# A change to a kernel

A Trainium2 kernel in raw Bass. Each change is traced through the code before it is run; then its result is given, and at the end why.

## The inputs

From the reference program:

~~~python
D_MODEL = 1024
BATCH = 1
SEQ = 512
DEPTH = 1
GRID_W = 64
CTX_LEN = 256
RET_HEADS = 8
RET_QK_DIM = 64
RET_V_DIM = 128
RET_QK_WIDTH = RET_HEADS * RET_QK_DIM
RET_V_WIDTH = RET_HEADS * RET_V_DIM
CHUNK = 128
ROPE_BASE = 10000.0
FOURIER_GROUPS = 4
FOURIER_GROUP_DIM = 128
FOURIER_WIDTH = FOURIER_GROUPS * FOURIER_GROUP_DIM
Q_OFF = 0
K_OFF = Q_OFF + RET_QK_WIDTH
V_OFF = K_OFF + RET_QK_WIDTH
G_OFF = V_OFF + RET_V_WIDTH
F_OFF = G_OFF + RET_V_WIDTH
IN_COLS = F_OFF + FOURIER_WIDTH
N_BRANCHES = 2
FFN_DIM = 2816
CONV_W = 3
N_MOD = 6
EPS = 1e-6
A_GROUPS = 8
A_WIDTH = 1024
A_GROUP_DIM = A_WIDTH // A_GROUPS
N_HEADS = 16
N_KV_HEADS = 4
HEAD_DIM = 64
B_WIDTH = N_HEADS * HEAD_DIM
KV_WIDTH = N_KV_HEADS * HEAD_DIM
WINDOW = 128
BLOCK = 128
N_EXPERTS = 16
CAPACITY_FACTOR = 2
D_EXPERT = 2048
OFF_U = 0
OFF_VA = OFF_U + A_WIDTH
OFF_Q = OFF_VA + A_WIDTH
OFF_K = OFF_Q + B_WIDTH
OFF_VB = OFF_K + KV_WIDTH
OFF_GATE = OFF_VB + KV_WIDTH
_drawn_inputs = setup_inputs
def setup_inputs(seed=0):
    out = dict(first_inputs(seed))
    for name, value in second_inputs(seed + 1).items():
        if name != "x":
            out[name + "_2"] = value
    return out
def setup_inputs(seed=0):
    import zlib
    import numpy as np
    out = dict(_drawn_inputs(seed))
    spreads = {}
    factors = {'b_mod': 4.787,
     'norm1_w': 4.223,
     'b_branch_gate': 8.0,
     'norm2_w': 3.28,
     'conv_b': 8.0,
     'ctx_2': 8.0,
     'c_ctx_2': 6.144,
     'b_ada_2': 5.752,
     'norm1_g_2': 8.0,
     'b_merge_gate_2': 8.0,
     'gmlp_ln_g_2': 8.0,
     'gmlp_ln_b_2': 8.0,
     'b_spatial_2': 8.0,
     'attn_sink_2': 8.0,
     'w_proj_b_2': 3.289,
     'norm2_g_2': 8.0}
    for name, (base, spread) in spreads.items():
        noise = np.random.default_rng([zlib.crc32(name.encode()), seed]).standard_normal(out[name].shape)
        drawn = base * np.exp(spread * noise) if base else spread * noise
        out[name] = __import__('jax').numpy.asarray(drawn.astype(out[name].dtype))
    for name, factor in factors.items():
        out[name] = (out[name] * factor).astype(out[name].dtype)
    return out
~~~

## The kernel

This version passes the check below. Parts that the changes do not touch are left out, as marked.

~~~python
from contextlib import ExitStack
import numpy as np
import concourse.bass as bass
from concourse import mybir
F32 = mybir.dt.float32
F32R = mybir.dt.float32r
ALU = mybir.AluOpType
ACT = mybir.ActivationFunctionType
AX = mybir.AxisListType
P = 128
D = 1024
KT = D // P
L = 512
TT = L // P
LC = 256
CT = LC // P
SLOTS = 6
RAW = 3
HIGH = 3
ESLOTS = 8
SLOT = 4096
# ... lines 22 to 60 left out
class Banks:
    def __init__(self):
        self.tiles, self.where, self.units = [], {}, []
    def add(self, name, by, width=1):
        if width == 2 and len(self.units) % 2:
            self.units.append(None)
        i = len(self.tiles)
        assert name not in self.where, name
        nth = sum(1 for t in self.tiles if t[1] == by) + 1
        self.tiles.append((name, by, len(self.units), nth, width))
        self.where[name] = i
        self.units += [i] * width
    def bank(self, name):
        return self.tiles[self.where[name]][2] % 8
    def before(self, name):
        _, _, u, _, w = self.tiles[self.where[name]]
        need = {}
        for v in range(u, u + w):
            for back in range(v - 8, -1, -8):
                if self.units[back] is not None:
                    _, by, _, nth, _ = self.tiles[self.units[back]]
                    need[by] = max(need.get(by, 0), nth)
                    break
# ... lines 84 to 91 stand in the diff
        b.add((tag, "wide"), "D")
    def mod_step(tag, c):
        if c:
            b.add((tag, "T", c - 1), "D")
        if c < PE_MODS:
            b.add((tag, c), "A")
    def merge(tag):
        for i, (kind, part, nq) in enumerate(MERGE):
            for n in range(4):
# ... lines 101 to 120 stand in the diff
        for t in range(TT):
            b.add(("v", hh, t), "D")
            if (hh, t) == (1, 1):
# ... lines 124 to 172 left out
    for hh in range(2):
# ... lines 174 to 198 left out
        for hh in range(2):
# ... lines 200 to 206 left out
def build_two_blocks(nc, x, c, ctx, c_ctx, w_mod, b_mod, norm1_w, w_in, ret_decay_f, ret_decay_b,
# ... lines 208 to 215 left out
    with es:
# ... lines 217 to 222 left out
        slots, slots_r = zip(*(two_types(f"weights{i}", SLOT) for i in range(SLOTS)))
        hT, hT_r = two_types("hT", KT, L)
        arena, arena_r = two_types("arena", AW)
        xT = sb("xT", KT, L)
        cst = sb("cst", NCONST)
        mean_ones = sb("mean_ones", P + 1)
        cols = sb("cols", 4, P)
        mod_cols, mod_cols2 = sb("mod_cols", 48, 2), sb("mod_cols2", 48, 2)
        scale_a = sb("scale_a", 3, KT)
# ... lines 232 to 250 left out
        def slot(i, k):
            return slots[i % SLOTS][:, :].rearrange("p (k n) -> p k n", k=k)
        names = """landed0 landed1 landed2 landed3 landed4 landed5 landed6 landed7 chunk_free tile_full freed_a freed_d consts_in
            vecs_in conv_in bcast_in dve_chain pool_chain ones_ready silu_ready mods_ready high_ready low_ready
            loads_turn merged_high merged_low branch_high branch_low act_high act_low h_plain
            h_rounded h4_ready sq_ready sum_ready quarter_high final_ready root_ready ctx_squared x_squared g_quarter recip_ready scaled h_ready rope_cos rope_in q_ready kw_ready
            decay_ready qdec_ready dist_in table_in table_arg table_exp table_ready o_square g_ready
            merged_ready conv_mid gelu_ready act_ready ln_ready ln_stats ln_root ya_ready exp_done
# ... lines 259 to 265 stand in the diff
        def tile(name):
            w = banks.tiles[banks.where[name]][4]
            k = banks.bank(name)
            return ps[:, k * 512:k * 512 + 512 * w]
# ... lines 270 to 277 left out
            last.then_inc(S["tile_full"], 1)
        def wait_full(eng, name):
            eng.wait_ge(S["tile_full"], banks.where[name] + 1)
            return tile(name)
        evacuated = {"A": 0, "D": 0}
        def free(name, by, last):
            _, b, _, nth, _ = banks.tiles[banks.where[name]]
            evacuated[by] += 1
            assert b == by and nth == evacuated[by], name
            if last is None:
                nc.vector.sem_inc(FREED[by], 1)
            else:
                last.then_inc(FREED[by], 1)
        def wait_freed(eng, name):
            _, by, _, nth, _ = banks.tiles[banks.where[name]]
            eng.wait_ge(FREED[by], nth)
# ... lines 294 to 296 left out
        chunk_at = {}
# ... lines 298 to 300 left out
        early = {"x": (3, x[0].rearrange("(t p) d -> p t d", p=P)),
                 ("mod1", 2): (5, kmaj(w_mod[0], 1024, 1536)),
                 "ctx": (4, ctx[0].rearrange("(t p) d -> p t d", p=P))}
        def mod1(i):
            chunk(("mod1", i), kmaj(w_mod[0], 512 * i, 512 * i + 512))
        def in1(i):
# ... lines 307 to 314 stand in the diff
        in1(6)
        mod1(5)
        for i, (kind, part, nq) in enumerate(MERGE):
# ... lines 318 to 322 left out
        def mod2(i):
# ... lines 324 to 348 left out
        order = {n: name for name, n in chunk_at.items()}
# ... lines 350 to 357 left out
        def landed(eng, name):
            if name in early:
                eng.wait_ge(S[f"landed{early[name][0]}"], 16)
                return early[name][0]
            n = chunk_at[name]
            if on_gpsimd_queue(name):
                loads = sum(on_gpsimd_queue(order[m]) for m in range(n % RAW, n + 1, RAW))
                eng.wait_ge(S[f"mod_landed{n % RAW}"], 16 * loads)
                return n % RAW
            loads = sum(queued_parts(m) for m in range(n % RAW, n + 1, RAW))
            eng.wait_ge(S[f"landed{n % RAW}"], 16 * loads)
            return n % RAW
# ... lines 370 to 373 left out
        def high_slot(i):
            return HIGH + i % 2
        def next_splits(issued, name):
            n = chunk_at[name]
            ahead = [i for i, m in enumerate(split) if m > n][:1]
            upto = ahead[0] + 1 if ahead and split[ahead[0]] <= n + 2 else len([m for m in split if m <= n])
            todo = range(issued[0], upto)
# ... lines 381 to 387 stand in the diff
                     ("in2", 6): ("vc2", 1)}
        for i in range(12):
            last_tile["mod1", i], last_tile["mod2", i] = ("mod1", i), ("mod2", i)
# ... lines 391 to 397 left out
            last_tile["up", j] = ("up", j, 3)
        def summed_mods(tag, c):
            return c - PE_MODS + 1 + (12 - PE_MODS if tag == "mod2" else 0)
        def wait_spent(sp, n):
            if order[n][0] in ("mod1", "mod2") and order[n][1] >= PE_MODS:
                sp.wait_ge(S["mod_summed"], summed_mods(*order[n]))
            elif order[n] in last_tile:
                sp.wait_ge(S["tile_full"], banks.where[last_tile[order[n]]] + 1)
            else:
                sp.wait_ge(S["chunk_free"], order[n][1] + 1)
# ... lines 408 to 420 left out
        TOKEN_ROOTS = {"n1": 1, "nc": 2, "nc2": 3}
        ctx_sums = small[:, 56:58]
        unused = at(0, TT, D)
        def squares(m, k):
            return at(4096 + 512 * k, L) if norm_tags[m] == "nf1" else sq8[:, k, :]
# ... lines 426 to 432 stand in the diff
        def m_sb(tag, c):
            return m_sbs[2 if tag == "mod2" else 1 if c >= 4 else 0][:, c % 2, :]
        h_high = slots_r[SLOTS - 1][:, :].rearrange("p (k n) -> p k n", k=KT)
        h_low = hT_r
        h_parts = (lambda k, a, b: h_high[:, k, a:b], lambda k, a, b: h_low[:, k, a:b])
        hc = at(10240, KT, LC)
        hc_highs = [at(0, 4, LC, rounded=True), at(9216, 4, LC, rounded=True)]
        hc_low = at(10240, KT, LC, rounded=True)
        hc_parts = (lambda k, a, b: hc_highs[k // 4][:, k % 4, a:b], lambda k, a, b: hc_low[:, k, a:b])
        obuf = at(0, 10, L)
        v1 = at(5120, TT, D)
        rope_cs = at(5120, 2, L)
        raw = at(6144, 2, L)
        rcos = at(7168, 2, L)
        rsin = at(8192, 2, L)
        kc = at(12288, CT, 512)
# ... lines 449 to 546 left out
        def _(sp):
            sp.dma_start(cst[:, :], consts).then_inc(S["consts_in"], 16)
            def early_load(name):
                i, src = early[name]
                k, w = src.shape[1], src.shape[2]
                sp.dma_start(slots[i][:, 0:k * w].rearrange("p (k n) -> p k n", k=k), src).then_inc(S[f"landed{i}"], 16)
            early_load("x")
            for n in range(NCH):
                if on_scalar_queue(order[n]) or on_gpsimd_queue(order[n]):
                    continue
                if n >= RAW:
# ... lines 558 to 564 stand in the diff
                        sp.dma_start(slots[sl][:, o:o + k * w].rearrange("p (k n) -> p k n", k=k),
                                     part).then_inc(S[f"landed{sl}"], 16)
                        o += k * w
                else:
# ... lines 569 to 577 stand in the diff
                    sp.dma_start(small[:, 24:40], attn_sink_2[0].partition_broadcast(P)).then_inc(S["bcast_in"], 16)
            def load(it, m):
                e, step = 2 * it + m % 2, m // 2 % STEPS
# ... lines 581 to 585 left out
                sp.dma_start(eslots[m % ESLOTS][:, :], src).then_inc(S[f"landed{m % ESLOTS}"], 16)
            sp.wait_ge(S["tile_full"], banks.where["m2", "proj", "b", 1, 3] + 1)
            load(0, SLOTS)
            for n in range(NCH - RAW, NCH):
                wait_spent(sp, n)
                load(0, n % RAW)
            for i in sorted(range(len(split) - 2, len(split)), key=high_slot):
                wait_spent(sp, split[i])
# ... lines 594 to 596 left out
            for j in range(STEPS):
                for r in range(2):
                    if r == 0:
                        sp.wait_ge(S["half_free"], 2 * j + 2)
                    else:
                        sp.wait_ge(S["chunk_free"], LOOP_FREE + 2 * j + 2)
                    for e in range(2):
                        src = w_exp_up_2[0, e, 256 * j:256 * j + 256, :].rearrange("(p r) n -> p r n", r=2)
                        sp.dma_start(eslots[2 * j + e][:, r * DE:(r + 1) * DE], src[:, r, :]).then_inc(
                            S[f"landed{2 * j + e}"], 16)
            for it in range(PAIRS):
                for m in range(2 * ESLOTS if it == 0 else 0, PAIR_CHUNKS - ESLOTS * (it == PAIRS - 1)):
                    sp.wait_ge(S["chunk_free"], LOOP_FREE + it * PAIR_CHUNKS + m - ESLOTS + 1)
                    load(it, m)
            for j in range(STEPS):
                sp.wait_ge(S["chunk_free"], LOOP_FREE + PAIRS * PAIR_CHUNKS - 2 * ESLOTS + 2 * j + 2)
                n = 4 if j == STEPS - 1 else 2
                for i in range(n):
                    for e in range(2):
                        sl, w = 2 * j + e, SLOT // n
# ... lines 617 to 619 left out
                        sp.dma_start(eslots[sl][:, i * w:(i + 1) * w], src[:, i * w:(i + 1) * w]).then_inc(done, 16)
            for t in range(TT - 1):
                sp.wait_ge(S["out_ready"], 2 * t + 2)
                sp.dma_start(out[0, t * P:(t + 1) * P, :], out_sb[:, t, :]).then_inc(S["stored"], 16)
            for hh in range(2):
                sp.wait_ge(S["out_ready"], 2 * TT - 1 + hh)
                sp.dma_start(out[0, L - P:L, hh * 512:(hh + 1) * 512],
                             out_sb[:, TT - 1, hh * 512:(hh + 1) * 512]).then_inc(S["stored"], 16)
            sp.wait_ge(S["stored"], 16 * (TT + 1))
        @block.tensor
        def _(pe):
# ... lines 631 to 637 stand in the diff
                return (slots[landed(pe, cname)][:, 0:kt * 512].rearrange("p (k n) -> p k n", k=kt),)
            def product(t, w, x, k, kt, w_range, x_range, w_first, kw=None):
                pairs = [(0, 0), (0, 1), (1, 0)] if len(w) == 2 else [(0, 0)]
                for n, (i, j) in enumerate(pairs):
# ... lines 642 to 645 left out
            def feature_tiles(cname, tnames, src, kt=KT, width=512, c0=0, between=None):
                w = parts_of(cname, kt)
                for n, tn in enumerate(tnames):
                    t = claim(pe, tn)[:, 0:width]
                    for k in range(kt):
                        last = product(t, w, src, k, kt, (c0 + n * P, c0 + n * P + P), (0, width), True)
                        if between and k == kt // 2:
                            between()
                    fill(tn, last)
            def first_tiles(cname, tnames, x, sem, ready, kt=KT, between=None):
                w = parts_of(cname, kt)
                ts = [claim(pe, tn) for tn in tnames]
                for k in range(kt):
                    pe.wait_ge(S[sem], ready + k + 1)
                    for n, t in enumerate(ts):
                        last = product(t, w, x, k, kt, (n * P, n * P + P), (0, L), True)
                        if k == kt - 1:
# ... lines 663 to 668 stand in the diff
                    o = claim(pe, tn)[:, 0:width]
                    for k in range(KT):
                        last = product(o, w, src, k, KT, (c0, c0 + width), (t * P, t * P + P), False)
                    fill(tn, last)
            def turn(name, parts):
                t = claim(pe, name)
                for o, src in parts:
                    rows = src.shape[0]
                    last = pe.transpose(t[:, o:o + rows], src, ident[0:rows, 0:rows])
                fill(name, last)
# ... lines 679 to 696 left out
            def spread(m, tag, width):
                pe.wait_ge(S["recip_ready"], m + 1)
                t = claim(pe, (tag, "wide"))
                for j in range(width // P):
                    last = pe.matmul(t[:, j * P:(j + 1) * P], recip[:, j:j + 1].broadcast_to([P, P]), ident,
                                     start=True, stop=True)
                fill((tag, "wide"), last)
            def mod_turn(tag, c):
                if c >= PE_MODS:
                    pe.wait_ge(S["mod_summed"], summed_mods(tag, c))
                    t = claim(pe, (tag, "T", c))
                    for j in range(4):
                        last = pe.matmul(t[:, j:j + 1], m_sb(tag, c)[:, j * P:(j + 1) * P], const("one"),
                                         start=True, stop=True)
                    fill((tag, "T", c), last)
                    return
                wait_freed(pe, (tag, c))
                t = claim(pe, (tag, "T", c))
                for j in range(4):
                    last = pe.matmul(t[:, 2 * j:2 * j + 2], m_sb(tag, c)[:, j * P:(j + 1) * P],
# ... lines 717 to 729 stand in the diff
                fill((tag, c), last)
            def merge(tag):
                ready = 0 if tag == "m1" else FG + KT
                for i, (kind, part, nq) in enumerate(MERGE):
# ... lines 734 to 737 left out
                    else:
                        p = "ab".index(part)
                        high, low = (h_high, h_low)[p], branch_lows[tag][p]
                        x = (lambda k, a, b, v=high: v[:, k, a:b], lambda k, a, b, v=low: v[:, k, a:b])
                        kt = branches[tag][p][1]
# ... lines 743 to 766 left out
            def out_proj(tag, mtag, m, norm_tag):
# ... lines 768 to 774 left out
                for n in range(4, KT):
                    feature_tiles((tag, 1), [(tag, n)], x, c0=n % 4 * P,
                                  between=(lambda: route_step(6)) if (tag, n) == ("out2", 7) else None)
                    if tag == "out1" and n == 6:
                        mod_turn("mod1", 11)
                    for k in {4: (0, 1, 2, 3), 5: (4,), 6: (5,), 7: ()}[n]:
# ... lines 781 to 808 stand in the diff
                t = claim(pe, "S").rearrange("p (d j e) -> p d j e", d=2, j=4)
                for d in range(2):
                    for h in range(H1):
                        o = 64 * (h % 2)
                        for tt in range(CT):
# ... lines 814 to 851 left out
            pe.wait_ge(S["q_ready"], 8)
# ... lines 853 to 871 left out
            for g in range(FG):
                for m in range(2):
                    t = claim(pe, ("fa", g, m))
                    for k, c0, n in FA_PARTS:
                        pe.wait_ge(S["f_ready"], 1 if k >= 2 else 2)
# ... lines 877 to 890 left out
            for j in range(UPN):
                if j == 0:
                    first_tiles(("up", 0), [("up", 0, n) for n in range(4)], h_parts, "h_ready", 2 * KT,
                                between=lambda: mod_step("mod2", 0))
                else:
                    feature_tiles(("up", j), [("up", j, n) for n in range(4)], h_parts)
# ... lines 897 to 899 left out
            for j in range(6):
                kt = 4 if j < 5 else 2
# ... lines 902 to 1078 left out
            def expert_chunk(it, m, rows):
                sl = m % ESLOTS
# ... lines 1081 to 1221 left out
        def _(act_e):
            A = act_e.activation
            def copy_out(name, dst, func=ACT.Copy, width=512, **kw_):
                t = wait_full(act_e, name)[:, 0:width]
                free(name, "A", A(dst, t, func, **kw_))
# ... lines 1227 to 1242 left out
            def norm_root(m, tag, width, bias=eps_col):
                act_e.wait_ge(S["recip_ready"], m)
                copy_out(tag, root[:, 0:width // P], ACT.Sqrt, width=width // P, bias=bias)
            def norm_squares(m, tag, src, width, written=None, after=None):
# ... lines 1247 to 1254 stand in the diff
                            S["h4_ready"] if m == 6 else S["h_plain"], 1)
                    if k and high:
                        round_h(nth, k - 1, high, dst)
            def round_h(nth, k, high, src):
                act_e.wait_ge(S["h_plain"], KT * nth + k + 1)
                A(high(k, 0, src.shape[2]), src[:, k, :], ACT.Copy).then_inc(S["h_rounded"], 1)
            issued = [0]
            def prepare(name):
                for i in next_splits(issued, name):
                    sl = landed(act_e, order[split[i]])
                    if i >= 2:
                        wait_spent(act_e, split[i - 2])
                    else:
                        wait_full(act_e, (("xT", 7), ("cT", 3))[i])
                    n = split_words(i)
                    A(slots_r[high_slot(i)][:, 0:n], slots[sl][:, 0:n], ACT.Copy).then_inc(S["high_ready"], 1)
            def mod_load(tag, c):
                n = chunk_at[tag, c]
                wait_spent(act_e, n - RAW)
                act_e.dma_start(slot(n % RAW, KT), chunks[n][0]).then_inc(S[f"landed{n % RAW}"], 16)
            def half_high(kind, i, q):
# ... lines 1276 to 1280 left out
                A(slots_r[high_slot(at_split)][:, c], slots[split[at_split] % RAW][:, c], ACT.Copy).then_inc(
                    S["quarter_high"], 1)
                if q == 1:
                    act_e.wait_ge(S["quarter_high"], QUARTERS[kind, i] + 2)
                    act_e.sem_inc(S["high_ready"], 1)
            def mod_silu(vi):
                for r in range(2):
                    A(sc_pad[:, :, r], cols[:, vi, 8 * r:8 * r + 8], ACT.Silu).then_inc(S["silu_ready"], 1)
            def mod_rows(tag, c, ahead=True):
                if ahead:
                    prepare((tag, c))
                if c >= 2:
                    wait_full(act_e, (tag, "T", c - 2))
                copy_out((tag, c), m_sb(tag, c))
            def rope_raw(tag, i, g, rawbuf, scale):
                if g >= 2:
                    act_e.wait_ge(S["rope_cos"], g - 1)
                    act_e.wait_ge(S["q_ready"], g - 1)
                copy_out((tag, i), rawbuf[:, i % 2, :], ACT.Copy, scale=scale)
            def branch_highs(tag, p, ks):
                for k in ks:
                    A((h_high, h_low)[p][:, k, :], branch_views[tag][p][:, k, :], ACT.Copy).then_inc(
                        S["branch_high"], 1)
            def merge_gates(tag, vi):
                for i, (kind, part, nq) in enumerate(MERGE):
# ... lines 1306 to 1329 left out
                    if i == 7:
                        wait_full(act_e, (tag, "proj", "a", 1, 3))
                        for k in range(KT):
                            act_e.wait_ge(S["merged_ready"], (0 if tag == "m1" else KT) + k + 1)
                            A(h_high[:, k, :], merge_views[tag][0][:, k, :], ACT.Copy).then_inc(S["merged_high"], 1)
# ... lines 1335 to 1340 left out
            for i, r, v in rows:
                flat = v if len(v.shape) == 1 else v.rearrange("a n -> (a n)")
# ... lines 1343 to 1371 stand in the diff
            norm_affine(1, hc, LC, lambda k: scale_a[:, 1, k:k + 1], lambda k: mod_cols[:, k, 1:2],
                        hc_parts[0], 1)
            act_e.wait_ge(S["bcast_in"], 48)
            A(ea, decay, ACT.Exp).then_inc(S["decay_exp"], 1)
            act_e.wait_ge(S["decay_ready"], 1)
            for d in range(2):
                for t in range(CT):
                    c0 = CONST["age"][0] + 2 * d + t
                    A(ctxw[:, d, t, :], lg[:, 8 * d:8 * d + 8], ACT.Exp, scale=cst[:, c0:c0 + 1]).then_inc(
                        S["decay_exp"], 1)
# ... lines 1382 to 1392 stand in the diff
                    act_e.wait_ge(S["qdec_ready"], 2 * j)
                A(qdec[:, 0, :], tpos, ACT.Exp, scale=qcol[:, 0, j:j + 1]).then_inc(S["table_in"], 1)
# ... lines 1395 to 1404 left out
            def g_high(q):
# ... lines 1406 to 1412 left out
                A(slots_r[high_slot(g_split)][:, c], slots[split[g_split] % RAW][:, c], ACT.Copy).then_inc(
# ... lines 1414 to 1427 left out
            for j in range(H1 // 2 + 1):
# ... lines 1429 to 1433 left out
                if j == H1 // 2:
# ... lines 1435 to 1437 left out
                    act_e.sem_inc(S["high_ready"], 1)
# ... lines 1439 to 1519 left out
                    act_e.sem_inc(S["high_ready"], 1)
# ... lines 1521 to 1692 left out
        def _(ve):
# ... lines 1694 to 1698 left out
            def wide(v, *shape):
                return v.broadcast_to(list(shape))
            issued = [0]
            def prepare(name):
                for i in next_splits(issued, name):
                    sl, n = split[i] % RAW, split_words(i)
                    ve.wait_ge(S["high_ready"], i + 1)
                    ve.tensor_tensor(slots_r[sl][:, 0:n], slots[sl][:, 0:n],
                                     slots_r[high_slot(i)][:, 0:n].bitcast(F32), ALU.subtract).then_inc(
                        S["low_ready"], 1)
            def half_low(kind, i, q):
# ... lines 1710 to 1712 left out
                sl = split[at_split] % RAW
# ... lines 1714 to 1718 left out
            def low_h(nth, k, high, low, src):
                ve.wait_ge(S["h_rounded"], KT * nth + k + 1)
                ve.tensor_tensor(low(k, 0, src.shape[2]), src[:, k, :], high(k, 0, src.shape[2]).bitcast(F32),
                                 ALU.subtract).then_inc(S["h_ready"], 1)
# ... lines 1723 to 1737 left out
            def mod_columns(tag, c):
                cc, vi = (mod_cols, 0) if tag == "mod1" else (mod_cols2, 3)
                t = wait_full(ve, (tag, "T", c))
                b = cols[:, vi, V1["b_mod"] + 4 * c:V1["b_mod"] + 4 * c + 4]
                if c >= PE_MODS:
                    free((tag, "T", c), "D", ve.tensor_tensor(cc[:, 4 * c:4 * c + 4, 0], t[:, 0:4], b, ALU.add))
                    return
                free((tag, "T", c), "D", ve.tensor_tensor(
                    cc[:, 4 * c:4 * c + 4, :], t[:, 0:8].rearrange("p (a b) -> p a b", b=2),
                    wide(b.unsqueeze(2), P, 4, 2), ALU.add))
# ... lines 1748 to 1783 left out
            def rope_halves(tag, i, g, cs, rawbuf, rsinbuf, rcosbuf, dst):
                wait_freed(ve, (tag, i))
                if g in (0, 8):
                    ve.wait_ge(S["rope_in"], 16 if g == 0 else 32)
                for o in range(0, P, 32):
                    q = o + 32 if o % 64 == 0 else o - 32
                    last = ve.tensor_tensor(rsinbuf[q:q + 32, i % 2, :], rawbuf[o:o + 32, i % 2, :],
                                            cs[o:o + 32, 1, :], ALU.mult)
                link(last)
                ve.wait_ge(S["rope_cos"], g + 1)
                ve.tensor_tensor(dst, rsinbuf[:, i % 2, :], rcosbuf[:, i % 2, :], ALU.add).then_inc(S["q_ready"], 1)
# ... lines 1795 to 1798 left out
                free(name, "D", ve.tensor_tensor(dst.rearrange("p (h e) -> p h e", e=DV), t,
                                                 wide(negmean[:, 4:8].unsqueeze(2), P, 4, DV), ALU.add))
            def merged_rest(tag, k):
                ve.wait_ge(S["merged_high"], (0 if tag == "m1" else KT) + k + 1)
                ve.tensor_tensor(merged_low[tag][:, k, :], merge_views[tag][0][:, k, :],
                                 h_high[:, k, :].bitcast(F32), ALU.subtract).then_inc(S["merged_low"], 1)
            def branch_rest(tag, p):
                done = (0 if tag == "m1" else FG + KT) + (branches[tag][0][1] if p else 0)
                for k in range(branches[tag][p][1]):
                    ve.wait_ge(S["branch_high"], done + k + 1)
                    ve.tensor_tensor(branch_lows[tag][p][:, k, :], branch_views[tag][p][:, k, :],
                                     (h_high, h_low)[p][:, k, :].bitcast(F32), ALU.subtract).then_inc(
# ... lines 1811 to 1828 left out
                        free(name, "D", ve.tensor_tensor(v, t, v, ALU.mult))
# ... lines 1830 to 1842 left out
                    free(name, "D", ve.scalar_tensor_tensor(xT[:, n, :], t, cc[:, gate + n, 0:1], xT[:, n, :],
                                                            ALU.mult, ALU.add))
            def projected(tag, cc):
                prepare((tag, 0))
                if tag == "out2":
                    ve.wait_ge(S["router_in"], 16)
                    ve.tensor_tensor(sc_pad[:, :, NE:2 * NE], sc_pad[:, :, 0:NE],
                                     wide(scale_a[:, 2, :].unsqueeze(2), P, KT, NE), ALU.mult).then_inc(
                                         S["router_w"], 1)
                residual([(tag, n) for n in range(4)], 16, cc)
                if tag == "out1":
# ... lines 1854 to 1857 left out
                    prepare((tag, 1))
                    residual([(tag, 6)], 16, cc, 6)
                    mod_columns("mod1", 11)
                    residual([(tag, 7)], 16, cc, 7)
                    return
                free("rbias", "D", ve.tensor_copy(route_bias, wait_full(ve, "rbias")[:, 0:NE]))
# ... lines 1864 to 1893 stand in the diff
            ve.tensor_scalar(lg, ea, -1.0, None, ALU.mult).then_inc(S["decay_ready"], 1)
            ve.wait_ge(S["decay_ready"], 1)
# ... lines 1896 to 1899 left out
            ve.tensor_scalar(qcol[:, 2, :], qcol[:, 1, :], -float(L + 1), None, ALU.mult).then_inc(
                S["decay_ready"], 1)
# ... lines 1902 to 1907 stand in the diff
                for t in range(CT):
                    ve.tensor_tensor(kw[:, d, t, :].rearrange("p (h e) -> p h e", e=DK),
# ... lines 1910 to 1921 stand in the diff
                    centred(("v", hh, t), v1[:, t, hh * 512:(hh + 1) * 512])
                    if (hh, t) == (1, 1):
                        ss = wait_full(ve, "S")
                        free("S", "D", ve.tensor_copy(state[:, :, :, :].rearrange("p d j e -> p (d j e)"), ss))
            def finish_head(j, g):
                wait_freed(ve, ("var", j, g))
                link(ve.reciprocal(rinvs[j][g], rinvs[j][g]))
                ve.tensor_tensor(obuf[:, 2 * j + g, :], obuf[:, 2 * j + g, :], rinvs[j][g], ALU.mult).then_inc(
# ... lines 1930 to 1943 left out
            sl = split[g_split] % RAW
# ... lines 1945 to 1949 left out
            ve.wait_ge(S["high_ready"], g_split + 1)
            last.then_inc(S["low_ready"], 1)
# ... lines 1952 to 1956 left out
            for n in range(KT):
# ... lines 1958 to 1960 left out
                ve.tensor_tensor(obuf[:, n, :], at(10240 + 512 * n, L), obuf[:, n, :], ALU.mult).then_inc(
# ... lines 1962 to 1964 left out
            for t in range(2):
# ... lines 1966 to 1968 left out
                if t:
                    last.then_inc(S["f_ready"], 1)
# ... lines 1971 to 1973 left out
            ve.tensor_tensor(f_tok[:, 1, :], f_sums[:, 0, :], f_sums[:, 1, :], ALU.subtract).then_inc(
# ... lines 1975 to 2003 left out
                    free(("up", j, n), "D", ve.scalar_tensor_tensor(
                        conv[:, n, 0:L - 1], t[:, 1:L], cols[:, 2, f:f + 1], conv[:, n, 0:L - 1],
                        ALU.mult, ALU.add))
# ... lines 2007 to 2030 left out
            for n in range(KT):
                residual([("down", n)], 40, mod_cols, n)
                for q in {0: (0,), KT - 1: (1, 2, 3)}.get(n, ()):
                    ve.wait_ge(S["quarter_high"], QUARTERS["in2", 0] + q + 1)
                    c = slice(q * SLOT // 4, (q + 1) * SLOT // 4)
                    sl = split[first_in2] % RAW
# ... lines 2037 to 2140 left out
            def gate_low(q):
                sl = split[gate_split] % RAW
# ... lines 2143 to 2236 left out
            ve.tensor_tensor(rank[0:NE, :], rank[0:NE, :], chosen[0:NE, :], ALU.mult).then_inc(S["rank_masked"], 1)
# ... lines 2238 to 2442 left out
~~~

## The check

Each version is built for the chip and then run in the instruction-level simulator with its race detector on. The run must end, and the outputs must be finite and agree with the reference within bounds. A version can fail by a data race, a semaphore race, a deadlock, NaN or inf, wrong values, a read of memory that it has not written, or a refusal by the build. The simulator fills memory that was never written with NaN and refuses most reads of bytes that still belong to an earlier tile.

## Change 1, to the kernel above

~~~diff
--- before.py
+++ after.py
@@ -84,8 +84,9 @@
         return sorted(need.items())
 def plan_banks():
     b = Banks()
-    b.add("vecs", "D")
     for k in range(KT):
+        if k == 4:
+            b.add("vecs", "D")
         b.add(("xT", k), "AD"[k % 2])
     def norm(tag):
         b.add(tag, "A")
@@ -101,20 +102,22 @@
                 b.add((tag, kind, part, nq, n), "A" if kind == "gate" else "D")
             if tag == "m1" and i < 4:
                 b.add(("mod1", "T", 6 + i), "D")
-    mod_step("mod1", 0)
-    b.add(("n1", "wide"), "D")
-    for c in range(1, 4):
-        mod_step("mod1", c)
+    for c in range(4):
+        b.add(("mod1", c), "A")
+        if c == 1:
+            b.add(("n1", "wide"), "D")
+        else:
+            b.add(("mod1", "T", max(c - 1, 0)), "D")
     b.add(("mod1", "T", 3), "D")
     for k in range(KT // 2):
         b.add(("cT", k), "DA"[k // 2])
+    for i in range(4):
+        b.add(("qk1", i), "A")
     b.add(("nc", "wide"), "D")
     for i in range(4):
-        b.add(("qk1", i), "A")
+        b.add(("qk1", 4 + i), "A")
     for t in range(CT):
         b.add(("kc", t), "A")
-    for i in range(4):
-        b.add(("qk1", 4 + i), "A")
     for hh in range(2):
         for t in range(CT):
             b.add(("vc", hh, t), "D")
@@ -259,7 +262,7 @@
             kdup_ready mask_ready as_half as_full nm_ready sink_arg sink_exp at_full at_kept_a at_kept_d
             r_ready pv_full pv_free row_ready aff_exp router_in router_w aff_ready rank_ready sel_ready wsel_full
             wsel_ready xe_full xe_low xe_high gate_full up_full silu_done hm_ready hmt_full hmt_ready y_ready sc_full x_added
-            f_ready stored decay_exp stage2_in mod_summed half_free xe_first xe_first_kept aff_read chosen_ready rank_masked last0 last1 last2 last3 late0 late1 late2 rows_full rows_kept
+            f_ready stored decay_exp stage2_in first_half0 first_half1 first_low mod_summed half_free xe_first xe_first_kept aff_read chosen_ready rank_masked last0 last1 last2 last3 late0 late1 late2 rows_full rows_kept
             yg_ready tok_full tok_squared tok_root tok_recip out_ready mod_landed0 mod_landed1 mod_landed2""".split()
         S = {n: es.enter_context(nc.semaphore(n)) for n in names}
         FREED = {"A": S["freed_a"], "D": S["freed_d"]}
@@ -307,8 +310,8 @@
             chunk(("in1", i), kmaj(w_in[0], 512 * i, 512 * i + 512))
         mod1(0)
         mod1(1)
+        mod1(3)
         in1(0)
-        mod1(3)
         for i in range(1, 6):
             in1(i)
         mod1(4)
@@ -381,7 +384,7 @@
             issued[0] = max(issued[0], upto)
             return todo
         last_tile = {("down", 5): ("cT2", 3),
-                     ("in1", 0): ("qk1", 3), ("in1", 1): ("qk1", 7), ("in1", 2): ("v", 0, 3),
+                     ("in1", 0): ("qk1", 3), ("in1", 1): ("kc", CT - 1), ("in1", 2): ("v", 0, 3),
                      ("in1", 3): ("v", 1, 3), ("in1", 4): ("g", 3), ("in1", 5): ("g", 7), ("in1", 6): ("f", 3),
                      ("in2", 0): ("u", 3), ("in2", 1): ("u", 7), ("in2", 2): ("va", 0, 3),
                      ("in2", 3): ("va", 1, 3), ("in2", 4): ("q2", 3), ("in2", 5): ("q2", 7),
@@ -426,7 +429,8 @@
         final_w = cols[:, 0, V1["final"]:V1["final"] + KT]
         final_root, eps_squared = small[:, 48:56], small[:, 6:7]
         first_in2 = split.index(chunk_at["in2", 0])
-        QUARTERS = {("up", 1): 0, ("in2", 0): 2, ("in2", 1): 6}
+        QUARTERS = {("in1", 0): 0, ("up", 1): 2, ("in2", 0): 4, ("in2", 1): 8}
+        HALVED = {("mod1", 3): "first_half0", ("in1", 0): "first_half1"}
         root, recip = small[:, 40:44], small[:, 44:48]
         rows_v = at(5120, 4, P)
         m_sbs = [at(5632, 2, L), at(4096, 2, L), at(16384, 2, L)]
@@ -558,7 +562,11 @@
                     wait_spent(sp, n - RAW)
                 sl = n % RAW
                 src = chunks[n]
-                if len(src) == 1 or src[0].shape[2] == D:
+                if order[n] in HALVED:
+                    v = slot(sl, KT)
+                    sp.dma_start(v[:, 0:4, :], src[0][:, 0:4, :]).then_inc(S[HALVED[order[n]]], 16)
+                    sp.dma_start(v[:, 4:8, :], src[0][:, 4:8, :]).then_inc(S[f"landed{sl}"], 16)
+                elif len(src) == 1 or src[0].shape[2] == D:
                     o = 0
                     for part in src:
                         k, w = part.shape[1], part.shape[2]
@@ -569,9 +577,9 @@
                     v = slot(sl, 8)
                     sp.dma_start(v[:, :, 0:256], src[0]).then_inc(S[f"landed{sl}"], 16)
                     sp.dma_start(v[:, :, 256:512], src[1]).then_inc(S[f"landed{sl}"], 16)
+                if order[n] == ("mod1", 1):
+                    early_load(("mod1", 2))
                 if order[n] == ("in1", 0):
-                    early_load(("mod1", 2))
-                if order[n] == ("mod1", 3):
                     early_load("ctx")
                     for k, v in enumerate((ret_decay_f[0], ret_decay_b[0])):
                         sp.dma_start(small[:, 8 + 8 * k:16 + 8 * k], v.partition_broadcast(P)).then_inc(S["bcast_in"], 16)
@@ -631,7 +639,10 @@
             def parts_of(cname, kt=KT):
                 if chunk_at[cname] in split:
                     i = split.index(chunk_at[cname])
-                    pe.wait_ge(S["low_ready"], i + 1)
+                    if cname == ("in1", 0):
+                        pe.wait_ge(S["first_low"], 1)
+                    else:
+                        pe.wait_ge(S["low_ready"], i + 1)
                     sl = chunk_at[cname] % RAW, high_slot(i)
                     low, high = (slots_r[q][:, 0:split_words(i)].rearrange("p (k n) -> p k n", k=kt) for q in sl)
                     return high, low
@@ -663,6 +674,8 @@
                             fill(tnames[n], last)
                     if between and k == kt // 2 - 1:
                         between()
+                    if cname == ("in1", 0) and k == kt // 2 - 1:
+                        pe.wait_ge(S["low_ready"], 1)
             def token_tiles(cname, tnames, src, c0=0, width=512, t0=0):
                 w = parts_of(cname)
                 for t, tn in enumerate(tnames, t0):
@@ -717,13 +730,18 @@
                                      const("modsel"), start=True, stop=True)
                 fill((tag, "T", c), last)
             def mod_step(tag, c):
-                if c:
+                if c and tag == "mod2":
                     mod_turn(tag, c - 1)
                 if c >= PE_MODS:
                     return
-                w = slot(landed(pe, (tag, c)), KT)
+                halved = (tag, c) in HALVED
+                w = slot(chunk_at[tag, c] % RAW if halved else landed(pe, (tag, c)), KT)
                 t = claim(pe, (tag, c))
                 for k in range(KT):
+                    if halved and k == 0:
+                        pe.wait_ge(S[HALVED[tag, c]], 16)
+                    if halved and k == 4:
+                        landed(pe, (tag, c))
                     g = 32 * (k % 4)
                     last = pe.matmul(t[g:g + 32, :], sc_pad[:, k, :], w[:, k, :],
                                      start=(k < 4), stop=(k >= 4), tile_position=(0, g))
@@ -781,28 +799,32 @@
                         if tag == "out2":
                             route_step(k)
             pe.wait_ge(S["consts_in"], 16)
-            pe.wait_ge(S["vecs_in"], 16 * 15)
-            pe.wait_ge(S["conv_in"], 16 * 3)
-            turn("vecs", [(i * P, rows_v[0:r, i, :]) for i, r in enumerate((104, 88, 88, 104))])
             w = slot(landed(pe, "x"), TT)
             for k in range(KT):
+                if k == 4:
+                    pe.wait_ge(S["vecs_in"], 16 * 15)
+                    pe.wait_ge(S["conv_in"], 16 * 3)
+                    turn("vecs", [(i * P, rows_v[0:r, i, :]) for i, r in enumerate((104, 88, 88, 104))])
                 turn(("xT", k), [(t * P, w[:, t, k * P:(k + 1) * P]) for t in range(TT)])
             pe.wait_ge(S["ones_ready"], 4)
             pe.wait_ge(S["silu_ready"], 2)
-            mod_step("mod1", 0)
-            spread(0, "n1", L)
-            for c in range(1, 4):
+            for c in range(4):
                 mod_step("mod1", c)
+                if c == 1:
+                    spread(0, "n1", L)
+                else:
+                    mod_turn("mod1", max(c - 1, 0))
             mod_turn("mod1", 3)
-            w = slot(landed(pe, "ctx"), TT)
-            for k in range(KT // 2):
-                turn(("cT", k), [(j * LC + t * P, w[:, t, (2 * k + j) * P:(2 * k + j + 1) * P])
-                                 for j in range(2) for t in range(CT)])
+            def first_context():
+                w = slot(landed(pe, "ctx"), TT)
+                for k in range(KT // 2):
+                    turn(("cT", k), [(j * LC + t * P, w[:, t, (2 * k + j) * P:(2 * k + j + 1) * P])
+                                     for j in range(2) for t in range(CT)])
+            first_tiles(("in1", 0), [("qk1", i) for i in range(4)], h_parts, "h_ready", 0, between=first_context)
             spread(1, "nc", LC)
-            first_tiles(("in1", 0), [("qk1", i) for i in range(4)], h_parts, "h_ready", 0)
+            feature_tiles(("in1", 1), [("qk1", 4 + i) for i in range(4)], h_parts)
             pe.wait_ge(S["h_ready"], 16)
             token_tiles(("in1", 1), [("kc", t) for t in range(CT)], hc_parts)
-            feature_tiles(("in1", 1), [("qk1", 4 + i) for i in range(4)], h_parts)
             def context_state():
                 pe.wait_ge(S["kw_ready"], 4)
                 wait_freed(pe, ("vc", 1, CT - 1))
@@ -1247,8 +1269,10 @@
                 A(small[:, 4:5], eps_col, ACT.Sqrt)
                 square_tiles(m, src, width, written, after=after)
                 norm_root(m, tag, width)
-            def norm_affine(m, dst, width, a, shift, high=None, nth=None):
+            def norm_affine(m, dst, width, a, shift, high=None, nth=None, between=None):
                 for k in range(KT + 1):
+                    if between and k == 3:
+                        between()
                     if k < KT:
                         act_e.wait_ge(S["scaled"], KT * m + k + 1)
                         A(dst[:, k, 0:width], dst[:, k, 0:width], ACT.Identity, bias=shift(k), scale=a(k)).then_inc(
@@ -1343,29 +1367,44 @@
                 n = flat.shape[0] // P
                 act_e.dma_start(rows_v[r:r + n, i, :], flat.rearrange("(r p) -> r p", p=P)).then_inc(S["vecs_in"], 16)
             act_e.wait_ge(S["ones_ready"], 4)
-            wait_freed(act_e, "vecs")
-            mod_silu(0)
             x_tok = slots[landed(act_e, "x")][:, :].rearrange("p (t d) -> p t d", t=TT)
             x_sums = small[:, 60:64]
             for k in range(0, KT, 2):
+                if k == 4:
+                    wait_freed(act_e, "vecs")
+                    mod_silu(0)
+                if k == KT - 2:
+                    copy_out(("xT", k), xT[:, k, :])
+                    mod_rows("mod1", 0, ahead=False)
                 last = token_squares(x_tok, x_sums, (k // 2,))
-                if k == KT - 2:
-                    last.then_inc(S["x_squared"], 1)
-                copy_out(("xT", k), xT[:, k, :])
+                if k < KT - 2:
+                    copy_out(("xT", k), xT[:, k, :])
+            last.then_inc(S["x_squared"], 1)
             act_e.wait_ge(S["x_squared"], 1)
             token_root(0, x_sums, TT)
-            mod_rows("mod1", 0, ahead=False)
-            mod_rows("mod1", 1, ahead=False)
-            prepare(("mod1", 1))
-            mod_rows("mod1", 2, ahead=False)
-            mod_rows("mod1", 3, ahead=False)
+            for n in range(1, 4):
+                mod_rows("mod1", n, ahead=False)
+            def first_half(q):
+                if q:
+                    landed(act_e, ("in1", 0))
+                else:
+                    act_e.wait_ge(S[HALVED["in1", 0]], 16)
+                    wait_full(act_e, ("xT", KT - 1))
+                half = slice(q * SLOT // 2, (q + 1) * SLOT // 2)
+                A(slots_r[high_slot(0)][:, half], slots[chunk_at["in1", 0] % RAW][:, half], ACT.Copy).then_inc(
+                    S["quarter_high"], 1)
+                if q:
+                    act_e.wait_ge(S["quarter_high"], 2)
+                    act_e.sem_inc(S["high_ready"], 1)
+            first_half(0)
+            act_e.wait_ge(S["mods_ready"], 1)
+            norm_affine(0, hT, L, lambda k: scale_a[:, 0, k:k + 1], lambda k: mod_cols[:, k, 0:1],
+                        h_parts[0], 0, between=lambda: first_half(1))
+            issued[0] = 1
             c_tok = slots[landed(act_e, "ctx")][:, 0:CT * D].rearrange("p (t d) -> p t d", t=CT)
             token_squares(c_tok, ctx_sums, range(CT)).then_inc(S["x_squared"], 1)
             act_e.wait_ge(S["x_squared"], 2)
             token_root(1, ctx_sums, CT)
-            act_e.wait_ge(S["mods_ready"], 1)
-            norm_affine(0, hT, L, lambda k: scale_a[:, 0, k:k + 1], lambda k: mod_cols[:, k, 0:1],
-                        h_parts[0], 0)
             for k in range(2, KT // 2):
                 copy_out(("cT", k), hc[:, 2 * k:2 * k + 2, :].rearrange("p a b -> p (a b)"))
             prepare(("in1", 0))
@@ -1382,11 +1421,11 @@
             for i in range(4):
                 rope_raw("qk1", i, i, raw, DK ** -0.5)
             prepare(("in1", 1))
-            for t in range(CT):
-                copy_out(("kc", t), kc[:, t, :])
             for i in range(4, 8):
                 rope_raw("qk1", i, i, raw, 1.0)
             prepare(("in1", 2))
+            for t in range(CT):
+                copy_out(("kc", t), kc[:, t, :])
             def decayed_queries(j):
                 if j:
                     wait_full(act_e, ("o", j - 1, 1))
@@ -1864,30 +1903,41 @@
                 residual([(tag, 4)], 16, cc, 4)
                 prepare((tag, 1))
                 residual([(tag, n) for n in range(5, KT)], 16, cc, 5)
-            wait_full(ve, "vecs")
-            for i, r in enumerate((104, 88, 88, 104)):
-                last = ve.tensor_copy(cols[:, i, 0:r], tile("vecs")[:, i * P:i * P + r])
-            free("vecs", "D", last)
             for k in range(1, KT, 2):
+                if k == 5:
+                    wait_full(ve, "vecs")
+                    for i, r in enumerate((104, 88, 88, 104)):
+                        last = ve.tensor_copy(cols[:, i, 0:r], tile("vecs")[:, i * P:i * P + r])
+                    free("vecs", "D", last)
                 free(("xT", k), "D", ve.tensor_copy(xT[:, k, :], wait_full(ve, ("xT", k))))
+            mod_columns("mod1", 0)
             norm_recip(0, "n1", L)
             norm_scale(0, "n1", xT, hT, L)
-            mod_columns("mod1", 0)
-            mod_columns("mod1", 1)
-            prepare(("mod1", 1))
-            mod_columns("mod1", 2)
-            mod_columns("mod1", 3)
+            for n in range(1, 4):
+                mod_columns("mod1", n)
             mod_scales("mod1", (0, 1))
+            def first_half(q):
+                ve.wait_ge(S["quarter_high"], q + 1)
+                half = slice(q * SLOT // 2, (q + 1) * SLOT // 2)
+                sl = chunk_at["in1", 0] % RAW
+                if q:
+                    ve.wait_ge(S["high_ready"], 1)
+                ve.tensor_tensor(slots_r[sl][:, half], slots[sl][:, half], slots_r[high_slot(0)][:, half].bitcast(F32),
+                                 ALU.subtract).then_inc(S["low_ready" if q else "first_low"], 1)
+            first_half(0)
+            for k in range(KT):
+                low_h(0, k, *h_parts, hT)
+                if k == 2:
+                    first_half(1)
+            issued[0] = 1
             norm_recip(1, "nc", LC)
             for k in range(KT // 4):
                 free(("cT", k), "D", ve.tensor_copy(hc[:, 2 * k:2 * k + 2, :].rearrange("p a b -> p (a b)"),
                                                     wait_full(ve, ("cT", k))))
-            for k in range(KT):
-                low_h(0, k, *h_parts, hT)
             for k in (1, 3):
                 wait_freed(ve, ("cT", k))
+            prepare(("in1", 0))
             norm_scale(1, "nc", hc, hc, LC)
-            prepare(("in1", 0))
             for k in range(KT):
                 low_h(1, k, *hc_parts, hc)
             ve.wait_ge(S["decay_exp"], 1)
@@ -1902,6 +1952,10 @@
             for i in range(4):
                 rope_halves("qk1", i, i, rope_cs, raw, rsin, rcos, obuf[:, 2 + 2 * i, :])
             prepare(("in1", 1))
+            for i in range(4):
+                rope_halves("qk1", 4 + i, 4 + i, rope_cs, raw, rsin, rcos, obuf[:, 3 + 2 * i, :])
+            ve.wait_ge(S["q_ready"], 8)
+            prepare(("in1", 2))
             wait_freed(ve, ("kc", CT - 1))
             ve.wait_ge(S["decay_exp"], 5)
             for d in range(2):
@@ -1910,12 +1964,7 @@
                                      kc[:, t, :].rearrange("p (h e) -> p h e", e=DK),
                                      wide(ctxw[:, d, t, :].unsqueeze(2), P, H1, DK), ALU.mult).then_inc(
                                          S["kw_ready"], 1)
-            for i in range(4):
-                rope_halves("qk1", 4 + i, 4 + i, rope_cs, raw, rsin, rcos, obuf[:, 3 + 2 * i, :])
-            ve.wait_ge(S["q_ready"], 8)
             for hh in range(2):
-                if hh == 0:
-                    prepare(("in1", 2))
                 for t in range(CT):
                     centred(("vc", hh, t), vc[:, t, hh * 512:(hh + 1) * 512])
                 for t in range(TT):
~~~

### Trace

1. Hunks in order.
   - Plan: "vecs" moves between xT3 and xT4; the mod1, T and n1 tiles are reordered; qk1 0-3 come before "nc", and qk1 4-7 before kc.
   - Semaphores first_half0, first_half1 and first_low are added.
   - Chunk order: mod1 3 before in1 0. `last_tile` of in1 1 becomes kc.
   - `QUARTERS` shifts by 2; `HALVED` is new.
   - SP: halved loads; mod1 2 is issued earlier.
   - PE: `parts_of`, `first_tiles` and `mod_step` get new waits; the opening order changes; `first_context` runs inside in1 0.
   - ACT: `between` in `norm_affine`; new order; `first_half`; kc copied last.
   - DVE: matching order; `first_half`; kw after all the rope halves.

2. Plan units: xT0-3 0-3, vecs 4, xT4-7 5-8, mod1 0 9, T0 10, mod1 1 11, n1 12, mod1 2 13, T1 14, mod1 3 15, T2 16, T3 17, cT0-3 18-21, qk1 0-3 22-25, nc 26, qk1 4-7 27-30, kc 31-32. PE fills: xT0-3, vecs, xT4-7, (mod 0, T0), (mod 1, n1), (mod 2, T1), (mod 3, T2), T3, then in1 0. Is qk1 claimed before cT though filled after? `ts = [claim...]` takes banks 6,7,0,1, while cT uses banks 2-5, so the open sums stay apart. cT fills at k=3 and qk1 at k=7, which is plan order.

3. `free` asserts the order. ACT: xT0, 2, 4, 6, mod1 0, 1, 2, 3, cT2, cT3, qk1 0-3, qk1 4-7, kc. Plan "A" list: the same. DVE: xT1, xT3, vecs, xT5, xT7, T0, n1, T1, T2, T3, cT0, cT1, nc. Plan "D" list: the same, so no assertion falls here.

4. Chunks: mod1 0, mod1 1, mod1 3, in1 0, in1 1, in1 2 are n=0..5 in slots 0,1,2,0,1,2. Does in1 0 overwrite mod1 0 too early? `wait_spent(sp, n - RAW)` waits for mod1 0's tile_full. in1 1 waits for mod1 1, in1 2 for mod1 3, and in1 3 (n=6) for qk1 3.

5. Landed counts: a halved chunk adds 16 to `landed{sl}` for its second half only. `landed` for in1 0 sums m=0,3; at one part each this is 32, and mod1 0 plus the second half supply 32. `queued_parts` is left out; each of these chunks has one part, as it had when loaded whole. The first half has its own semaphore, so a mix of increments cannot meet either wait. PE waits for first_half0 at k=0 and for landed2 at k=4. ACT waits for first_half1 in `first_half(0)` and for landed0 in `first_half(1)`.

6. High slot 3 holds x. `first_half(0)` writes it after `wait_full(act_e, ("xT", KT - 1))`, so all PE transposes are done; ACT's own token squares come before, and `x_squared` was awaited. Half 0 is words 0-2047, exactly k=0..3. DVE subtracts after quarter_high 1 and raises first_low; PE waits for first_low, which also orders ACT's high half. At k=3 PE waits for low_ready 1, raised by the subtraction of half 1 after quarter_high 2 and high_ready 1. Thus k=4..7 are covered.

7. Can ACT and DVE lock? ACT runs `first_half(1)` before index 3 of `norm_affine`, with roundings 0 and 1 issued. DVE runs low_h 0,1,2 and then `first_half(1)`. low_h 2 needs rounding 2, issued in ACT's iteration 3 after `first_half(1)`, which waits only for DMA and ACT's own increments. No cycle forms. PE's context transposes need h_ready 4; DVE's low_h loop needs nothing from PE beyond finished tiles.

8. Slot 5 holds mod1 2 and becomes h_high. ACT rounds after copying mod1 2's rows, which waited for that tile, so PE has finished reading. Slot 4 holds ctx and becomes high slot 1: `prepare(("in1", 0))`, with `issued[0] = 1`, gives i=1 (split[1] is 4 <= 5), and waits for cT3; ACT's own ctx reads come earlier.

9. Next prepares: in1 1 yields i=2 and waits for qk1 3 before reusing slot 3. in1 2 yields i=3 and calls `wait_spent` of in1 1, now kc 1. ACT waits there before copying kc: does kc need ACT? kc sits in banks 7 and 0, after qk1 1 and qk1 2, both copied earlier; h_ready 16 comes from DVE's second low_h, before any rope. So kc fills. DVE's prepare waits for high_ready 4, after q_ready 8, which needs from ACT only work that it issues before. Then DVE waits for kc freed, which ACT does next. It closes.

10. The middle: PE at `spread(1)` needs recip_ready 2. DVE reaches norm_recip after low_h, and ACT's token_root(1) follows norm_affine(0). qk1 7 in bank 6 needs qk1 0 freed, by ACT's first rope_raw after norm_affine(1); that needs nc filled, which precedes qk1 4. DVE's norm_scale needs nc and, before it, high_ready 2; ACT gives that after copying cT2 and cT3. No loop.

11. Memory under the moved reads: hc high parts are words 0-1023 and 9216-10239. The rope outputs obuf rows 2-9 are words 1024-5119; rsin is 8192-9215; hc is 10240-12287. None overlaps the hc operands that kc now reads later. v1 (5120-9215) is written after q_ready 8. raw over the odd mod rows follows qk1 full, hence T3. The rope table load's wait is left out.

12. mod_silu reads cols after `wait_freed(act_e, "vecs")`; mod_columns 0 reads cols after T0, which depends on silu. ACT's x_squared increment lies on the last token square, now the last instruction of the loop. PE's vecs turn keeps both of its DMA waits.

13. The quarter counter: in1 0 adds 2, and up 1, in2 0 and in2 1 start at 2, 4, 8 against 0, 2, 6. The printed waits read `QUARTERS`, apart from those of `first_half`, which count from 0. Other users of the counter are left out.

14. `mod_step` drops its turn for mod1; the PE loop issues T0, T1 and T2 once each, and T3 is issued once after it.

15. Weighing: no fault follows from the printed lines. The riskiest access is PE reading in1 0's first half while the second is still being split, and `pe.wait_ge(S["first_low"], 1)` with the low_ready wait at k=3 closes it. The forecast is a pass; the remaining doubt lies in the unseen rope load and Pool programme.

Verdict before the run: it passes the check (chance of passing: 80 in 100).

### Result

The version passed the check.

## Why change 1 passed

A near version failed with a data race:

~~~text
RaceCondition: Single-core race (core 0)
WRITE(weights1) without proper synchronization with prior op READ(weights1_r) which is PE instruction #301, but this WRITE is only synchronized with PE instructions through #298. The current op is SDMA packets on HWDGE queue of SP (qSPDynamicHW) engines 0,1,2,3,4,5,6,7,8,9,10,11,12,13,14,15 (#16 on engine 0).
Prior Instruction I-946 :  PE Matmult out=[dt.float32@ps_set+3584:[[4096, 128], [1, 512]]] in=[dt.float32r@weights1_r_set:[[4096, 128], [1, 512]], dt.float32r@arena_r_set:[[18432, 128], [1, 128]]] start_tensor_calc=False stop_tensor_calc=False tile_size=(128, 128) tile_position=(0, 0) 
[cut]
~~~

From that version to this one:

~~~diff
--- before.py
+++ after.py
@@ -385,5 +385,5 @@
             return todo
         last_tile = {("down", 5): ("cT2", 3),
-                     ("in1", 0): ("qk1", 3), ("in1", 1): ("qk1", 7), ("in1", 2): ("v", 0, 3),
+                     ("in1", 0): ("qk1", 3), ("in1", 1): ("kc", CT - 1), ("in1", 2): ("v", 0, 3),
                      ("in1", 3): ("v", 1, 3), ("in1", 4): ("g", 3), ("in1", 5): ("g", 7), ("in1", 6): ("f", 3),
                      ("in2", 0): ("u", 3), ("in2", 1): ("u", 7), ("in2", 2): ("va", 0, 3),
@@ -1424,7 +1424,7 @@
             for i in range(4, 8):
                 rope_raw("qk1", i, i, raw, 1.0)
+            prepare(("in1", 2))
             for t in range(CT):
                 copy_out(("kc", t), kc[:, t, :])
-            prepare(("in1", 2))
             def decayed_queries(j):
                 if j:
@@ -1953,4 +1953,8 @@
                 rope_halves("qk1", i, i, rope_cs, raw, rsin, rcos, obuf[:, 2 + 2 * i, :])
             prepare(("in1", 1))
+            for i in range(4):
+                rope_halves("qk1", 4 + i, 4 + i, rope_cs, raw, rsin, rcos, obuf[:, 3 + 2 * i, :])
+            ve.wait_ge(S["q_ready"], 8)
+            prepare(("in1", 2))
             wait_freed(ve, ("kc", CT - 1))
             ve.wait_ge(S["decay_exp"], 5)
@@ -1961,10 +1965,5 @@
                                      wide(ctxw[:, d, t, :].unsqueeze(2), P, H1, DK), ALU.mult).then_inc(
                                          S["kw_ready"], 1)
-            for i in range(4):
-                rope_halves("qk1", 4 + i, 4 + i, rope_cs, raw, rsin, rcos, obuf[:, 3 + 2 * i, :])
-            ve.wait_ge(S["q_ready"], 8)
             for hh in range(2):
-                if hh == 0:
-                    prepare(("in1", 2))
                 for t in range(CT):
                     centred(("vc", hh, t), vc[:, t, hh * 512:(hh + 1) * 512])
~~~

The place most easily broken is the reuse of raw slot 1. Chunks mod1 0, mod1 1, mod1 3, in1 0 to in1 4 are n=0 to 7, so in1 1 (n=4) and in1 4 (n=7) share weights1. `wait_spent(sp, n - RAW)` holds the load of in1 4 until the tile that `last_tile` names for in1 1 is full.

The change makes PE read in1 1 for qk1 4-7 first and for kc last. `("in1", 1): ("kc", CT - 1)` therefore names the last reader. The near version still had `("qk1", 7)`, which let SP's DMA start while kc matmuls read the weights.

Its message fits. The WRITE is SP's DMA into weights1. The READ is a PE matmul with 512 columns of weights1_r, 128 columns of arena_r and output at ps+3584, which is bank 7. kc 0 is unit 31, bank 7, and its tokens come from the arena. The matmul is thus likely kc 0's and the load likely in1 4's; the message names neither. In the kernel before the change kc stood before qk1 4-7, so `("qk1", 7)` was right there.

The rule, from the code and the message: bytes of a slot may be refilled only after their last reader. What the near version would do on a chip was not run.

The trace in hindsight. The forecast was right. Steps 4 and 9 come nearest: step 4 stops at in1 3 (n=6), and step 9 uses kc 1 only for the high slot. The refill of raw slot 1 by in1 4 (n=7), where the near version raced, was not traced, and step 15 named another access as riskiest. The recounted units, banks, words and landed totals agree. Steps 5, 9, 11 and 13 lean on left-out lines: `queued_parts`, the `split` list and the raiser of rope_cos, the rope load's wait, and other users of the quarter counter. The pass settles these doubts for the simulator.

To carry over. When a change reorders the readers of a weight slot, check that the wait guarding the slot's next DMA load names the tile of the new last reader.
